# A change to a kernel

A Trainium2 kernel in raw Bass. Each change is traced through the code before it is run; then its result is given, and at the end why.

## The inputs

From the reference program:

~~~python
D_MODEL = 1024
BATCH = 1
SEQ = 256
DEPTH = 2
N_MIXERS = 4
EPS = 1e-6
MACARON_W = 0.5
D_FF = 2816
ROPE_BASE = 10000.0
REL_BUCKETS = 32
REL_MAX_DIST = 128
MLA_HEADS = 16
MLA_Q_RANK = 384
MLA_KV_RANK = 256
MLA_NOPE = 64
MLA_ROPE = 32
MLA_V = 64
MLA_Q_BLOCK = 128
RWKV_HEAD = 64
RWKV_HEADS = D_MODEL // RWKV_HEAD
RWKV_DECAY_LORA = 64
RWKV_A_LORA = 64
RWKV_GATE_LORA = 160
RWKV_GN_EPS = 64e-5
MOBA_HEADS = 16
MOBA_HEAD_DIM = D_MODEL // MOBA_HEADS
MOBA_BLOCK = 256
MOBA_TOPK = 3
MOBA_Q_CHUNK = 32
RET_HEADS = 4
RET_DK = D_MODEL // RET_HEADS
RET_DV = 2 * D_MODEL // RET_HEADS
RET_CHUNK = 128
RET_GN_EPS = 1e-5
DEPTH_2 = 1
CTX_LEN = 256
GRID_W = 64
MIX_WIDTH = D_MODEL
HY_WIDTH = MIX_WIDTH // 2
HG_WIDTH = MIX_WIDTH - HY_WIDTH
HG_HEADS = 4
HG_HEAD_DIM = HG_WIDTH // HG_HEADS
HY_ORDER = 2
HY_SHORT = 3
HY_BANDS = 16
HY_POS_DIM = 2 * HY_BANDS + 1
HY_FILTER_HIDDEN = 64
HY_DECAY_TARGET = 1e-2
HY_FAST_DECAY = 0.3
HY_SLOW_DECAY = 1.5
HY_WINDOW_SHIFT = 0.05
def setup_inputs(seed=0):
    out = dict(first_inputs(seed))
    for name, value in second_inputs(seed + 1).items():
        if name != "x":
            out[name + "_2"] = value
    return out
def setup_inputs(seed=0):
    import zlib
    import numpy as np
    out = dict(_drawn_inputs(seed))
    spreads = {}
    factors = {'mla_q_norm': 4.717,
     'rwkv_wd1': 4.492,
     'rwkv_wd2': 4.583,
     'rwkv_a0': 3.289,
     'rwkv_gn_b': 6.034,
     'ctx_2': 8.0,
     'c_ctx_2': 8.0,
     'norm1_g_2': 2.968,
     'hy_conv_b_2': 6.742,
     'hy_pos_b1_2': 3.593,
     'hy_freq1_2': 8.0,
     'hy_freq2_2': 8.0,
     'hy_norm_g_2': 4.83,
     'hg_lb_2': 6.098,
     'hg_norm_g_2': 6.924,
     'norm2_g_2': 5.123}
    for name, (base, spread) in spreads.items():
        noise = np.random.default_rng([zlib.crc32(name.encode()), seed]).standard_normal(out[name].shape)
        drawn = base * np.exp(spread * noise) if base else spread * noise
        out[name] = jnp.asarray(drawn.astype(out[name].dtype))
    for name, factor in factors.items():
        out[name] = (out[name] * factor).astype(out[name].dtype)
    return out
~~~

## The kernel

This version passes the check below. Parts that the changes do not touch are left out, as marked.

~~~python
from contextlib import ExitStack
import numpy as np
import concourse.bass as bass
from concourse import mybir
P = 128
D = 1024
KT = D // P
T = 256
TT = T // P
FF = 2816
FG = 256
NG = FF // FG
# ... lines 13 to 16 left out
EPS = 1e-6
HEADS = 16
NOPE, ROPE = 64, 32
QK = NOPE + ROPE
HD = 64
# ... lines 22 to 33 left out
SEQ_MOE = 52
PER_EXPERT = 24
ADA_FIRST = 2
N_MODS = 72 + 72 + 48
# ... lines 38 to 43 left out
def layout(sizes):
    at, out = 0, {}
# ... lines 46 to 121 left out
    first, last = np.log(1e-2) / 1.5, np.log(1e-2) / 0.3
    deltas = np.abs(np.linspace(first, last, HYW, dtype=np.float32))
    window = np.exp(-pos[:, None].astype(np.float64) * deltas[None, :]) + 0.05
    both = np.stack([window, window], 1)
# ... lines 126 to 148 left out
def lay_out(i):
# ... lines 150 to 174 left out
    out["c_rows"] = np.broadcast_to(np.concatenate([np.asarray(i[k]).reshape(1, D) for k in ("c", "c_2", "c_ctx_2")], 1),
                                    (P, 3 * D))
    ada = np.concatenate([np.asarray(i["ada_w"])[0].T, np.asarray(i["ada_w"])[1].T, np.asarray(i["ada_w_2"])[0].T])
    out["ada"] = ada.reshape(-1, 2, P, D).transpose(0, 2, 1, 3).reshape(-1, P, 2 * D)
# ... lines 179 to 181 left out
    out["ffn_down"] = np.asarray(i["ffn_w_out"]).reshape(NFFN * NG, 2, P, D).transpose(0, 2, 1, 3).reshape(NFFN * NG, P, SLOT)
# ... lines 183 to 188 left out
    ukv = np.concatenate([ukv[:, :, :NOPE].reshape(256, D), ukv[:, :, NOPE:].reshape(256, D)], 1)
# ... lines 190 to 192 left out
    low[0, :, :D] = k_major(dw)
    low[0, :64, D:] = np.asarray(i["rwkv_wd2"])[0]
    low[1, :, :KT * 160] = k_major(np.asarray(i["rwkv_wg1"])[0])
    low[2, :64, :D] = np.asarray(i["rwkv_wa2"])[0]
    low[2, :, D:] = np.asarray(i["rwkv_wg2"])[0][:P]
    low[3, :32, :D] = np.asarray(i["rwkv_wg2"])[0][P:]
# ... lines 199 to 204 left out
    out["w2"] = np.asarray(i["exp_w2_2"])[0].reshape(NE * 8, 2, P, D)
# ... lines 206 to 212 left out
def build(nc, a, out):
    with ExitStack() as ctx:
# ... lines 215 to 217 left out
        def sem(name):
            if name not in sems:
                sems[name] = ctx.enter_context(nc.semaphore(name))
            return sems[name]
# ... lines 222 to 227 left out
        mods = sb("mods", N_MODS)
        cmods = sb("cmods", 16)
        dots = sb("dots", 16)
        coef = sb("coef", 64)
        rstd = sb("rstd", T)
# ... lines 233 to 239 left out
        ADA0 = FFN0 - NADA * SLOT - 3 * D
        gate_w, up_w, down_w = (arena[:, FFN0 + i * SLOT:FFN0 + (i + 1) * SLOT] for i in range(3))
        c_rows = arena[:, FFN0 - 3 * D:FFN0]
        ps = ctx.enter_context(nc.psum_tensor("ps", [P, 8, 512], F32))
        def v(name, i=0, n=1):
            o, _ = VEC[name]
            return vec[:, o + i:o + i + n]
        def k(name, i=0, n=None):
            o, m = CON[name]
            return con[:, o + i:o + i + (m if n is None else n)]
# ... lines 250 to 254 left out
        x3, h3, sq3 = (tiles(t[:, :]) for t in (xT, hT, sq))
        gate3, up3 = tiles(gate_w[:, :], FG), tiles(up_w[:, :], FG)
        down3 = tiles(down_w[:, :], D)
        sil3, hid3 = tiles(sil[:, :]), tiles(hid[:, :])
        ident, ones, blk = k("ident"), k("ones"), k("blk")
# ... lines 260 to 262 left out
        def ada_slot(j):
            return tiles(ar(ADA0 + j * SLOT, SLOT), D)
        def acc(m):
# ... lines 266 to 271 stand in the diff
            return ap.unsqueeze(1).to_broadcast([ap.shape[0], n, ap.shape[1]])
        m_c = tiles(ar(0, 6 * T))
        m_q = tiles(ar(1536, HEADS * T))
        m_k = tiles(ar(5632, HEADS * T))
        m_v = tiles(ar(9728, TT * D), D)
# ... lines 277 to 282 left out
        m_o = h3
# ... lines 284 to 335 left out
        ctx3 = tiles(ar(B1 + 6144, 2048))
        hc3 = tiles(ar(B1 + 17408, 2048))
        mix3 = h3
# ... lines 339 to 344 left out
        e_h = tiles(ar(0, TT * D), D)
# ... lines 346 to 363 left out
        o_row = tiles(ar(23024, TT * D), D)
# ... lines 365 to 391 left out
        def _(sp):
            for dst, name in ((con, "con"), (vec, "vec"), (xT, "xT")):
                sp.dma_start(dst[:, :], a[name]).then_inc(sem("start_landed"), 16)
            sp.dma_start(c_rows, a["c_rows"]).then_inc(sem("start_landed"), 16)
            def ada_round(r, wait):
                for j in range(NADA):
                    if wait:
                        sp.wait_ge(sem("ada_used"), 4 * r - 3 + j)
                    sp.dma_start(ada_slot(j).rearrange("p a b -> p (a b)"), a["ada"][4 * r + j, :, :]) \
                        .then_inc(sem(f"ada_landed{j}"), 16)
            def ffn(n):
                with sp.Fori(0, NG) as g:
                    t = g + NG * n
                    sp.wait_ge(sem("gate_used"), t + 1)
                    sp.dma_start(gate_w[:, :], a["ffn_gate"][t, :, :]).then_inc(sem("gate_landed"), 16)
                    sp.wait_ge(sem("gate_up_ready"), 2 * t + 1)
                    sp.dma_start(up_w[:, :], a["ffn_up"][t, :, :]).then_inc(sem("up_landed"), 16)
                    sp.wait_ge(sem("down_used"), t + 1)
                    sp.dma_start(down_w[:, :], a["ffn_down"][t, :, :]).then_inc(sem("down_landed"), 16)
                    if n < 2:
                        ada_round(t + ADA_FIRST, True)
            def load(seq):
                if seq >= NRING:
                    name, n = slot_done(seq - NRING)
                    sp.wait_ge(sem(name), n)
                sp.dma_start(slot(seq), a["ring_w"][seq, :, :]).then_inc(sem(f"ring_landed{seq % NRING}"), 16)
            def expert_load(e, j):
                dst = slot(SEQ_MOE + j)
                if j < 8:
                    d = sp.dma_start(dst, a["w1"][8 * e + j, :, :])
                elif j < 16:
                    d = sp.dma_start(dst, a["w3"][8 * e + (j - 8), :, :])
                else:
                    d = sp.dma_start(tiles(dst, D), a["w2"][8 * e + (j - 16), :, :, :].rearrange("t p n -> p t n"))
# ... lines 426 to 430 left out
                load(seq)
            ffn(1)
# ... lines 433 to 439 stand in the diff
            for seq in range(SEQ_B2, SEQ_B2 + NRING):
                load(seq)
            sp.wait_ge(sem("filter_done"), 2)
            sp.dma_start(ctx3.rearrange("p a b -> p (a b)"), a["ctxT"]).then_inc(sem("ctx_landed"), 16)
            for seq in range(SEQ_B2 + NRING, SEQ_MOE):
                load(seq)
# ... lines 446 to 452 stand in the diff
                    sp.wait_ge(sem("moe_slot"), PER_EXPERT * e + (j - NRING + 1))
                    expert_load(e, j)
                for j in range(NRING):
                    sp.wait_ge(sem("moe_slot"), PER_EXPERT * e + (PER_EXPERT - NRING + j + 1))
                    expert_load(e + 1, j)
            for j in range(NRING, PER_EXPERT):
                sp.wait_ge(sem("moe_slot"), PER_EXPERT * (NE - 1) + j - NRING + 1)
                expert_load(NE - 1, j)
            sp.wait_ge(sem("row_ready"), 1)
            sp.dma_start(out.rearrange("(t p) n -> p t n", p=P), o_row).then_inc(sem("out_stored"), 16)
            sp.wait_ge(sem("out_stored"), 16)
        @block.tensor
        def _(pe):
            mm, tr = nc.tensor.matmul, nc.tensor.transpose
# ... lines 467 to 476 stand in the diff
                    if b < len(signals):
# ... lines 478 to 493 stand in the diff
                            last.then_inc(sem("gate_used"), 1)
                        else:
                            pe.wait_ge(sem("up_landed"), 16 * t + 16)
                        for kt in range(KT):
                            last = mm(ps[:, ft, T:2 * T], up3[:, kt, ft * P:(ft + 1) * P], h3[:, kt, :],
# ... lines 499 to 501 left out
                    for ft in range(2):
                        pe.wait_ge(sem("hid_ready"), 2 * t + ft + 1)
                        for m in range(KT):
                            last = mm(acc(m), down3[:, ft, m * P:(m + 1) * P], hid3[:, ft, :],
                                      start=False, stop=True, skip_group_check=True)
                    last.then_inc(sem("down_used"), 1)
            def k_outer(out_of, seq0, rhs3, done):
                for kt in range(KT):
                    if kt % 2 == 0:
                        landed(seq0 + kt // 2)
                    for m in range(KT):
                        last = mm(out_of(m), slot(seq0 + kt // 2)[:, (kt % 2) * D + m * P:(kt % 2) * D + (m + 1) * P],
                                  rhs3[:, kt, :], start=(kt == 0 and m % 2 == 0), stop=kt == KT - 1,
                                  skip_group_check=True)
# ... lines 516 to 526 stand in the diff
                pe.wait_ge(sem("mla_c"), 4)
                for o, k0, k1 in ((0, 0, 3), (T, 3, 5)):
                    for kt in range(k0, k1):
                        last = mm(ps[:, 3, o:o + T], ones, sq3[:, kt, :], start=kt == k0, stop=kt == k1 - 1)
# ... lines 531 to 550 left out
                for i in range(4):
                    tt, hb = i // 2, i % 2
                    for kt in range(2):
                        last = mm(ps[:, 4 + i, :], m_c[:, 3 + kt, tt * P:(tt + 1) * P],
                                  slot(6 + kt)[:, D + hb * 512:D + (hb + 1) * 512], start=kt == 0, stop=kt == 1)
# ... lines 556 to 593 left out
                k_outer(acc, 8, m_o, "proj_slot")
# ... lines 595 to 600 left out
            def rwkv():
# ... lines 602 to 617 left out
                for m in range(KT):
                    last = mm(half(0, m), slot(12)[0:64, D + m * P:D + (m + 1) * P], hid3[0:64, 0, :], start=True, stop=True)
# ... lines 620 to 629 left out
                for m in range(KT):
                    mm(half(0, m), slot(14)[:, D + m * P:D + (m + 1) * P], sil3[:, 0, :], start=True, stop=False)
# ... lines 632 to 651 left out
                for p, (name, left, right) in enumerate(c_first):
                    for c in range(NCH):
                        cut = slice(c * CH, (c + 1) * CH)
                        if p >= 2:
                            n = {2: 0, 3: 1, 5: 2, 7: 3}.get(p)
                            if n is None:
# ... lines 658 to 660 left out
                        heads((4 * p + c) % 8, left[:, :, cut], k("i64") if right is None else right[:, :, cut]) \
# ... lines 662 to 702 left out
                            pe.wait_ge(sem("rw_y"), c - 2)
                        heads(5 + (c - 1) % 2, c_ab[c - 1], k("i64")).then_inc(sem("rw_out"), 1)
                pe.wait_ge(sem("rwkv_y"), 1)
# ... lines 706 to 712 stand in the diff
                mm(ps[0:64, 1, 0:T], f_pos[0:64, 64:128], f_in[0:64, 0, 0:T], start=True, stop=True) \
                    .then_inc(sem("filter_mm"), 1)
                pe.wait_ge(sem("filter_sin"), 2)
# ... lines 716 to 719 left out
                for o in range(2):
                    pe.wait_ge(sem("filter_abs"), o + 1)
                    for n in range(4):
                        last = mm(ps[:, o, :], ones, sq[:, n * HYW:(n + 1) * HYW], start=n == 0, stop=n == 3)
                    last.then_inc(sem("filter_l1"), 1)
                cos, sin, cosq = bigt("cos", T), bigt("sin", T), bigt("cosq", P)
                for o in range(2):
# ... lines 727 to 729 left out
                    for ft in range(2):
                        for tt in range(TT):
                            mm(ps[:, 2 + ft, :], cos[:, tt, ft * P:(ft + 1) * P], f_sum[:, tt, :], start=tt == 0, stop=tt == 1)
                        for tt in range(TT):
                            mm(ps[:, 4 + ft, :], sin[:, tt, ft * P:(ft + 1) * P], f_dif[:, tt, :], start=tt == 0, stop=tt == 1)
                    for tt in range(TT):
# ... lines 736 to 745 stand in the diff
                        pe.wait_ge(sem("b2_evac"), u - 6)
                    w = tiles(slot(SEQ_B2 + s), 256)
                    for j in range(2):
                        o = ps[:, u % 7, j * T:(j + 1) * T]
                        for kt in range(KT):
                            if what == "i":
                                last = mm(o, src[:, kt, j * P:(j + 1) * P], w[:, kt, :], start=kt == 0, stop=kt == KT - 1)
                            else:
                                last = mm(o, w[:, kt, j * P:(j + 1) * P], src[:, kt, :], start=kt == 0, stop=kt == KT - 1)
                    last.then_inc(sem("b2_unit"), 1)
            def hgrn():
# ... lines 757 to 808 left out
                for b in range(2):
                    last = mm(ps[:, 4 + b, :], ones, sq[:, b * 512:(b + 1) * 512], start=True, stop=True)
                last.then_inc(sem("hg_out"), 1)
            def hyena():
# ... lines 813 to 819 left out
                for o in range(2):
# ... lines 821 to 824 left out
                    for ft in range(2):
                        for b, table in ((0, cos), (2, sinq)):
                            for tt in range(TT):
                                u = y_t[:, tt, 0:HYW] if o == 0 else y_z[:, tt, :]
                                last = mm(ps[:, b + ft, :], table[:, tt, ft * P:(ft + 1) * P], u, start=tt == 0, stop=tt == 1)
# ... lines 830 to 841 left out
                    last.then_inc(sem("hy_back"), 1)
                pe.wait_ge(sem("hy_mixed"), 4)
# ... lines 844 to 852 stand in the diff
                    for kt in range(KT):
                        last = mm(ps[:, 4, tt * NE:(tt + 1) * NE], h3[:, kt, tt * P:(tt + 1) * P], v("rw", kt * NE, NE),
# ... lines 855 to 879 left out
            def experts():
                open_banks(4)
                with pe.Fori(0, NE) as e:
# ... lines 883 to 899 left out
                    for j in range(8):
                        w = weights(16 + j)
                        for t2 in range(2):
                            n, i = (2 * j + t2) // 4, (2 * j + t2) % 4
                            for nn in range(2):
                                q = 64 * nn + 32 * t2
                                last = mm(ps[q:q + 32, 3, :], e_hT[:, i, 32 * n:32 * n + 32],
                                          w[:, t2 * D + nn * 512:t2 * D + (nn + 1) * 512],
# ... lines 908 to 919 left out
            norm(0)
            ffn(0, 1)
            norm(1)
            mla()
            norm(2)
            ffn(1, 3)
            norm(3)
            ffn(2, 4)
            norm(4)
            rwkv()
            norm(5)
            ffn(3, 6)
            filters()
            norm(6)
            norm(7)
            norm(8)
            b2_in()
            hgrn()
            hyena()
            norm(9)
# ... lines 940 to 948 stand in the diff
        def _(act):
            f = nc.scalar.activation
            def copy(dst, src):
                return f(dst, src, ACT.Copy)
            def two(ap):
                return ap.rearrange("p b (h t) -> p (b h) t", t=T)
            n_root = [0]
            def root(buf):
# ... lines 957 to 970 stand in the diff
                    for ft in range(2):
                        act.wait_ge(sem("gate_up_ready"), 2 * t + ft + 2)
                        f(sil3[:, ft, :], ps[:, ft, 0:T], ACT.Silu).then_inc(sem("silu_ready"), 1)
            def mla():
# ... lines 975 to 979 left out
                f(sq3[:, 0:5, :], m_c[:, 0:5, :], ACT.Square).then_inc(sem("mla_c"), 1)
# ... lines 981 to 990 left out
                for b in range(4):
# ... lines 992 to 995 left out
                    for hh in range(4):
                        f(m_p0[:, hh, :], ps[:, s, hh * P:(hh + 1) * P], ACT.Exp, bias=st[:, 8 + hh:9 + hh],
                          scale=QK ** -0.5, accum_out=st[:, 16 + hh:17 + hh]).then_inc(sem("mla_exp"), 1)
                        f(m_p1[:, hh, :], half(s + 1, hh), ACT.Exp, bias=st[:, 12 + hh:13 + hh],
                          scale=QK ** -0.5, accum_out=st[:, 20 + hh:21 + hh]).then_inc(sem("mla_exp"), 1)
# ... lines 1001 to 1007 left out
            def rwkv():
# ... lines 1009 to 1016 left out
                for n, (dst, bias) in enumerate(((r_w, "w0"), (r_a, "a0"))):
                    act.wait_ge(sem("rwkv_low2"), n + 1)
                    for m in range(KT):
                        last = f(dst[:, m, :], half(0, m), ACT.Sigmoid, bias=v(bias, m))
# ... lines 1021 to 1028 left out
                for m in range(KT):
                    last = f(r_x[:, m, :], half(0, m), ACT.Copy, scale=v("k_k", m))
# ... lines 1031 to 1034 left out
                f(sq3, r_x, ACT.Square).then_inc(sem("rwkv_kk2"), 1)
                root(sq3)
# ... lines 1037 to 1039 left out
                f(r_e2, r_g, ACT.Exp, scale=-1.0).then_inc(sem("rwkv_E"), 1)
                act.wait_ge(sem("rwkv_Gp"), 1)
                f(r_e3, r_w, ACT.Exp).then_inc(sem("rwkv_E"), 1)
                for p, (name, left, right) in enumerate(c_first):
                    if right is None:
# ... lines 1045 to 1074 left out
            def b2_in():
                for u, (s, what, context) in enumerate(B2_UNITS):
                    act.wait_ge(sem("b2_unit"), u + 1)
                    src = ps[:, u % 7, :]
                    src2 = src.rearrange("p (h t) -> p h t", t=T)
# ... lines 1080 to 1092 left out
            def hgrn():
# ... lines 1094 to 1104 left out
                f(sq3[:, 0:4, :], g_F[:, 0], ACT.Square).then_inc(sem("hg_os"), 1)
                root(g_F[:, 1])
            def hyena():
                act.wait_ge(sem("hg_mixed"), 1)
                for m in range(12):
                    f(y_c[:, m, :], hy_p[:, m, :], ACT.Identity, scale=v("conv_w", 12 + m), bias=v("conv_b", m)) \
# ... lines 1111 to 1115 left out
                for tt in range(TT):
                    f(sq[:, tt * HYW:(tt + 1) * HYW], y_m[:, tt, :], ACT.Square, accum_out=small[:, 208 + tt:209 + tt]) \
                        .then_inc(sem("hy_square"), 1)
                root(small[:, 208:210])
                for m in range(4):
                    act.wait_ge(sem("hy_back"), m + 1)
                    f(mix3[:, m, :], ps[:, m, 0:T], ACT.Copy, scale=v("hy_norm_g", m)).then_inc(sem("hy_mixed"), 1)
# ... lines 1123 to 1135 left out
            def experts():
                with act.Fori(0, NE) as e:
                    act.wait_ge(sem("moe_slot"), PER_EXPERT * e + 8)
                    f(e_s, ps[:, 0, :], ACT.Silu).then_inc(sem("moe_silu"), 1)
                    act.wait_ge(sem("moe_turned"), e + 1)
                    copy(e_hT, ps[:, 2, :].rearrange("p (i c) -> p i c", c=P)).then_inc(sem("moe_hT"), 1)
                    act.wait_ge(sem("moe_slot"), PER_EXPERT * e + PER_EXPERT)
# ... lines 1143 to 1170 stand in the diff
            act.wait_ge(sem("row_turned"), 1)
            copy(o_row, ps[:, 0:4, :].rearrange("p (t b) c -> p t (b c)", t=TT)).then_inc(sem("row_ready"), 1)
# ... lines 1173 to 1179 stand in the diff
        @block.vector
        def _(dve):
            n_order = [0]
            def done(ins):
                n_order[0] += 1
                ins.then_inc(sem("dve_order"), 1)
                dve.wait_ge(sem("dve_order"), n_order[0])
            tt_, ts, stt, cp = (nc.vector.tensor_tensor, nc.vector.tensor_scalar, nc.vector.scalar_tensor_tensor,
# ... lines 1188 to 1191 left out
            n_root = [0]
            def inverse_root(ins, buf):
                n_root[0] += 1
# ... lines 1195 to 1219 stand in the diff
                                                   1.0, 0.0, ALU.mult, ALU.add, dots[:, col:col + 1]).then_inc(sem(done_sem), 1)
                dve.wait_ge(sem("ada_kept"), r)
                for j in range(NADA):
                    dve.wait_ge(sem(f"ada_landed{j}"), 16 * r + 16)
                    w = ada_slot(j)
                    if context:
                        dve.wait_ge(sem("ada_context"), 9 * (r - 18) + 2 * j)
                        for i in range(2):
                            dot(w[:, i, :], 2, 8 + 2 * j + i, i, ar(0, 2 * D), "ada_context")
# ... lines 1229 to 1234 left out
                cp(mods[:, bass.ds(8 * r, 8)], dots[:, 0:8]).then_inc(sem("ada_kept"), 1)
                if context:
                    dve.wait_ge(sem("ada_context"), 9 * (r - 18) + 8)
                    cp(cmods[:, bass.ds(8 * (r - 18), 8)], dots[:, 8:16]).then_inc(sem("ada_context"), 1)
            def hidden(t):
                for ft in range(2):
                    dve.wait_ge(sem("silu_ready"), 2 * t + ft + 1)
                    tt_(hid3[:, ft, :], sil3[:, ft, :], ps[:, ft, T:2 * T], ALU.mult).then_inc(sem("hid_ready"), 1)
            def ffn(n):
                for lo, hi, row, context in {0: [(0, NG, 0, False)], 1: [(0, 5, 0, False), (5, 7, 1, True), (7, NG, 1, False)]} \
# ... lines 1245 to 1250 left out
                    with dve.Fori(lo, hi) as g:
                        t = g + NG * n
                        hidden(t)
                        if row is not None:
# ... lines 1255 to 1257 left out
            def ada_bias(lo, hi, kept):
                dve.wait_ge(sem("ada_kept"), kept)
                done(tt_(mods[:, lo:hi], mods[:, lo:hi], v("ada_b", lo, hi - lo), ALU.add))
# ... lines 1261 to 1263 left out
            def mla():
                dve.wait_ge(sem("mla_in"), 7)
                r2 = m_rope
                done(ts(r2[:, 0, :], ps[:, 3, 0:T], 1.0 / 384, EPS, ALU.mult, ALU.add))
                inverse_root(ts(r2[:, 1, :], ps[:, 3, T:2 * T], 1.0 / 256, EPS, ALU.mult, ALU.add), r2)
                for m in range(5):
                    g = v("q_norm", m) if m < 3 else v("kv_norm", m - 3)
                    last = stt(out=m_c[:, m, :], in0=m_c[:, m, :], scalar=g, in1=r2[:, 0 if m < 3 else 1, :],
# ... lines 1272 to 1278 left out
                cp(m_k[64:96, 1:HEADS, :], bcm(m_k[64:96, 0, :], HEADS - 1)).then_inc(sem("mla_k_rope"), 1)
                for b in range(8):
                    dve.wait_ge(sem("mla_q"), b + 1)
                    q, src = m_q[:, 2 * b:2 * b + 2, :], ps[:, b, :].rearrange("p (h t) -> p h t", t=T)
                    done(tt_(q[64:96], src[64:96], bcm(rope[64:96, :], 2), ALU.mult))
                    done(tt_(m_rope[64:96], src[96:128], bcm(rope[96:128, :], 2), ALU.mult))
# ... lines 1285 to 1289 left out
                for b in range(4):
# ... lines 1291 to 1293 left out
                    done(tt_(s0, s0, bcm(k("causal"), 4), ALU.add))
                    done(tt_(s1[:, :, P:T], s1[:, :, P:T], bcm(k("causal"), 4), ALU.add))
                    done(red(st[:, 0:4], s0, AXX, ALU.max))
                    done(red(st[:, 4:8], s1, AXX, ALU.max))
                    ts(st[:, 8:16], st[:, 0:8], -(QK ** -0.5), None, ALU.mult).then_inc(sem("mla_max"), 1)
# ... lines 1299 to 1302 left out
                    dve.wait_ge(sem("mla_turned"), b + 1)
                    cp(m_t1, s0).then_inc(sem("mla_t1"), 1)
# ... lines 1305 to 1311 stand in the diff
                for n, part in enumerate((3, 4, 5, 0, 1, 2)):
                    dst = r_b if n % 2 else r_g
# ... lines 1314 to 1319 left out
                    for m in range(KT):
                        last = stt(out=dst[:, m, :], in0=r_x[:, m, :], scalar=v("mu", 8 * part + m), in1=h3[:, m, :],
# ... lines 1322 to 1324 left out
                done(ts(r_w, r_w, -float(np.exp(-0.5)), None, ALU.mult))
                dve.wait_ge(sem("rwkv_rkv"), 2)
                for m in range(KT):
                    last = ts(r_g[:, m, :], r_a[:, m, :], -1.0, v("k_a", m), ALU.add, ALU.mult)
                done(last)
                done(stt(out=r_k, in0=r_g, scalar=1.0, in1=r_k, op0=ALU.add, op1=ALU.mult))
                dve.wait_ge(sem("rwkv_rkv"), 3)
                for m in range(KT):
                    last = stt(out=r_b[:, m, :], in0=r_r[:, m, :], scalar=v("r_k", m), in1=r_k[:, m, :],
# ... lines 1334 to 1342 left out
                ts(sq3, two(ps[:, 0:4, :]), 1e-24, None, ALU.max).then_inc(sem("root_in"), 1)
                dve.wait_ge(sem("root_out"), n_root[0])
                nc.vector.reciprocal(sq3, sq3)
# ... lines 1346 to 1350 left out
                done(tt_(r_x, r_x, sq3, ALU.mult))
                done(tt_(r_a, r_a, r_x, ALU.mult))
                dve.wait_ge(sem("rwkv_E"), 3)
                stt(out=r_x, in0=r_x, scalar=-1.0, in1=r_e3, op0=ALU.mult, op1=ALU.mult)
# ... lines 1355 to 1359 left out
                for p, (name, left, right) in enumerate(c_first):
                    if right is not None:
                        for c in range(NCH):
                            src = heads((4 * p + c) % 8)
                            n += 1
                            dve.wait_ge(sem("rw_first"), 4 * p + c + 1)
                            if name == "m":
                                nc.vector.copy_predicated(c_t[c], bcm(low[:, 0:HD], KT), src).then_inc(sem("rw_first_d"), 1)
                                dve.wait_ge(sem("rw_first_d"), n)
                                nc.vector.copy_predicated(c_tt[c], bcm(up[:, 0:HD], KT), c_ab[c]).then_inc(sem("rw_T"), 1)
                            else:
                                dst = {"ab": c_ab, "ak": c_ak, "rb": c_rb, "rk": c_rk}[name][c]
                                tt_(dst, src, bcm(k("before" if name in ("ab", "ak") else "upto"), KT), ALU.mult) \
                                    .then_inc(sem("rw_first_d"), 1)
                for lev in range(1, 6):
                    for c in range(NCH):
                        dve.wait_ge(sem("rw_Z"), 4 * (lev - 1) + c + 1)
                        dve.wait_ge(sem("rw_T"), 4 * (lev - 1) + c + 1)
                        at = slice(lev * HD, (lev + 1) * HD)
                        if lev < 5:
                            nc.vector.copy_predicated(c_t[c], bcm(low[:, at], KT), heads(c))
                        nc.vector.copy_predicated(c_tt[c], bcm(up[:, at], KT), heads(4 + c)).then_inc(sem("rw_T"), 1)
                for c in range(NCH):
# ... lines 1383 to 1392 left out
                    done(ts(st[:, 0:8], st[:, 0:8], 1.0 / HD, None, ALU.mult))
# ... lines 1394 to 1396 left out
                    inverse_root(ts(st[:, 8:16], st[:, 8:16], 1.0 / HD, GN_EPS, ALU.mult, ALU.add), st[:, 8:16])
# ... lines 1398 to 1404 left out
            def filters():
# ... lines 1406 to 1419 left out
                for n, (b, fr) in enumerate((("pos_b1", "freq1"), ("pos_b2", "freq2"))):
# ... lines 1421 to 1426 left out
                    ts(arg, arg, 3.1415925, -3.1415925, ALU.min, ALU.max).then_inc(sem("filter_arg"), 1)
# ... lines 1428 to 1435 left out
                for o in range(2):
# ... lines 1437 to 1439 left out
                    rn, bias = f_rn[:, o, :], f_bias[:, o, :]
# ... lines 1441 to 1444 left out
                    tt_(f_B[o], ps[:, 4:6, :], bcm(rn, 2), ALU.mult).then_inc(sem("filter_done"), 1)
# ... lines 1446 to 1453 left out
            def hgrn():
# ... lines 1455 to 1467 left out
                ts(g_q, g_q, float(P) ** -0.5, None, ALU.mult).then_inc(sem("hg_gates"), 1)
# ... lines 1469 to 1472 left out
                for lev in range(NLEV + 2):
# ... lines 1474 to 1497 left out
                    if lev <= NLEV:
                        dve.wait_ge(sem("hg_level"), lev + 1)
                        for d in range(2):
                            for tt in range(TT):
                                src = ps[:, 4 * (lev % 2) + 2 * d + tt, :].rearrange("p (h s) -> p h s", s=P)
# ... lines 1503 to 1510 left out
                inverse_root(ts(r, two(ps[:, 4:6, :]), 1.0 / P, EPS, ALU.mult, ALU.add), r)
                done(stt(out=o, in0=o, scalar=v("hg_norm_g"), in1=r, op0=ALU.mult, op1=ALU.mult))
                tt_(mix3[:, 4:8, :], o, g_g, ALU.mult).then_inc(sem("hg_mixed"), 1)
            def hyena():
                rows = T // GRID
                for m in range(12):
# ... lines 1517 to 1519 left out
                    done(stt(out=y[:, :, 1:GRID], in0=p_[:, :, 0:GRID - 1], scalar=v("conv_w", m), in1=y[:, :, 1:GRID],
                             op0=ALU.mult, op1=ALU.add))
                    last = stt(out=y[:, :, 0:GRID - 1], in0=p_[:, :, 1:GRID], scalar=v("conv_w", 24 + m),
                               in1=y[:, :, 0:GRID - 1], op0=ALU.mult, op1=ALU.add)
                last.then_inc(sem("hy_conv"), 1)
                for o in range(2):
                    dve.wait_ge(sem("hy_u"), o + 1)
                    tmp = sq[:, 1024:1536]
                    for ft in range(2):
                        uc, us = ps[:, ft, :], ps[:, 2 + ft, :]
                        A, B, Dd = f_A[o][:, ft, :], f_B[o][:, ft, :], (f_D[o] if ft == 0 else f_A[o][:, 1, :])
                        done(tt_(y_cc[:, ft, :], uc, A, ALU.mult))
                        done(tt_(tmp, us, B, ALU.mult))
                        done(tt_(y_cc[:, ft, :], y_cc[:, ft, :], tmp, ALU.subtract))
                        done(tt_(y_ss[:, ft, :], uc, B, ALU.mult))
                        done(tt_(tmp, us, Dd, ALU.mult))
                        last = tt_(y_ss[:, ft, :], y_ss[:, ft, :], tmp, ALU.add)
# ... lines 1537 to 1542 left out
                inverse_root(ts(small[:, 208:210], small[:, 208:210], 1.0 / HYW, EPS, ALU.mult, ALU.add), small[:, 208:210])
                tt_(y_m, y_m, bc(small[:, 208:210], HYW), ALU.mult).then_inc(sem("hy_normed"), 1)
            def routing():
# ... lines 1546 to 1556 left out
                for tt in range(TT):
                    done(tt_(e_diag[:, tt * NE:(tt + 1) * NE, :], bcm(ident, NE), bc(e_aff[:, tt, :], P), ALU.mult))
                dve.wait_ge(sem("early_landed"), 16)
                before = n_order[0]
                for e in range(NE):
# ... lines 1562 to 1564 left out
                    for tt in range(TT):
                        cmp = e_cmp[:, 4 * (e % 2) + 2 * tt:4 * (e % 2) + 2 * tt + 2, :]
                        stt(out=cmp[:, 0, :], in0=half(0, e), scalar=e_aff[:, tt, e:e + 1], in1=unit, op0=ALU.is_gt,
                            op1=ALU.mult, accum_out=e_rank[:, tt, e:e + 1])
                        last = stt(out=cmp[:, 1, :], in0=half(0, e), scalar=e_aff[:, tt, e:e + 1], in1=e_early[:, tt, :],
# ... lines 1570 to 1574 left out
                for tt in range(TT):
                    done(tt_(e_sel[:, tt], bcm(k("iota"), NE), bc(e_rank[:, tt, :], CAP), ALU.is_equal))
# ... lines 1577 to 1582 left out
            def experts():
                def tokens(at):
                    cp(e_xe, e_x[:, :, at]).then_inc(sem("moe_x"), 1)
# ... lines 1586 to 1596 left out
                gated(NE - 1)
            def site(layer, s):
                return 72 * layer + 24 * s
# ... lines 1600 to 1606 stand in the diff
            ada_bias(0, 16, ADA_FIRST)
            modulated(0, 0, 0, 0.5)
            with dve.Fori(0, NG) as g:
# ... lines 1610 to 1615 left out
            modulated(1, 0, 1, 1.0)
# ... lines 1617 to 1619 left out
            modulated(2, 0, 2, 0.5)
# ... lines 1621 to 1624 left out
            done(tt_(cmods[:, :], cmods[:, :], v("ada_b", 144, 16), ALU.add))
            modulated(3, 1, 0, 0.5)
            gate_of(site(1, 0) + 16, 0.5)
            ffn(2)
            modulated(4, 1, 1, 1.0)
# ... lines 1630 to 1632 left out
            modulated(5, 1, 2, 0.5)
            gate_of(site(1, 2) + 16, 0.5)
            ffn(3)
# ... lines 1636 to 1656 stand in the diff
    import concourse.bacc as bacc
    from concourse.bass_utils import run_bass_kernel_spmd
    laid = lay_out(inputs)
# ... lines 1660 to 1664 left out
    out = nc.dram_tensor("out_0", (T, D), F32, kind="ExternalOutput").ap()
    build(nc, args, out)
    r = run_bass_kernel_spmd(nc, [arrays], core_ids=[0])
    return r.results[0]["out_0"].reshape(1, T, D)
~~~

## The check

Each version is built for the chip and then run in the instruction-level simulator with its race detector on. The run must end, and the outputs must be finite and agree with the reference within bounds. A version can fail by a data race, a semaphore race, a deadlock, NaN or inf, wrong values, a read of memory that it has not written, or a refusal by the build. The simulator fills memory that was never written with NaN and refuses most reads of bytes that still belong to an earlier tile. The race detector takes semaphore waits and drains, with what follows from them, as order. Queue order serves between TensorE's matmuls and transposes, except in the row-tile case below; on another engine it does not order a compute instruction's write after an earlier compute instruction's read, whatever the distance. It also counts as data races, when nothing orders them, two engines on one PSUM bank and 32-partition quadrant, reads included; two matmuls from different row tiles of one tiling mode into one bank and quadrant; and two Pool instructions in which different Q7 cores both read or both write the same 16 partitions, the cores being counted from each operand's start partition. A wait on an engine's compute instruction covers its earlier compute instructions. Most reads of SBUF or PSUM bytes last written under another tensor's name are refused, padding included.

## Change 1, to the kernel above

~~~diff
--- before.py
+++ after.py
@@ -266,6 +266,8 @@
             return ps[:, 2 + m // 2, (m % 2) * T:(m % 2 + 1) * T]
         def half(bank, m):
             return ps[:, bank + m // 2, (m % 2) * T:(m % 2 + 1) * T]
+        def norm_sums(i):
+            return ps[:, 0 if i == 10 else 7, 0:T]
         def bc(ap, n):
             return ap.unsqueeze(2).to_broadcast([ap.shape[0], ap.shape[1], n])
         def bcm(ap, n):
@@ -433,7 +435,7 @@
             ffn(2)
             for seq in range(SEQ_RWKV, SEQ_B2):
                 load(seq)
-            sp.wait_ge(sem("x_ready"), 5)
+            sp.wait_ge(sem("x_ready"), 5 * KT)
             for dst, name in ((big, "big"), (f_win, "win"), (f_pos, "pos_w"), (f_bias.rearrange("p a b -> p (a b)"), "hy_bias")):
                 sp.dma_start(dst, a[name]).then_inc(sem("filter_landed"), 16)
             ffn(3)
@@ -446,7 +448,7 @@
             for j in range(NRING):
                 sp.wait_ge(sem("proj_slot"), 8 + j + 1)
                 expert_load(0, j)
-            sp.wait_ge(sem("x_ready"), 8)
+            sp.wait_ge(sem("x_ready"), 8 * KT)
             sp.dma_start(e_early.rearrange("p a b -> p (a b)"), a["earlier"]).then_inc(sem("early_landed"), 16)
             with sp.Fori(0, NE - 1) as e:
                 for j in range(NRING, PER_EXPERT):
@@ -467,10 +469,12 @@
             def landed(seq):
                 pe.wait_ge(sem(f"ring_landed{seq % NRING}"), 16 * (seq // NRING + 1))
             def norm(i):
-                pe.wait_ge(sem("squares"), i + 1)
                 for kt in range(KT):
-                    last = mm(ps[:, 7, 0:T], ones, sq3[:, kt, :], start=kt == 0, stop=kt == KT - 1)
+                    pe.wait_ge(sem("squares"), 4 * i + kt // 2 + 1)
+                    last = mm(norm_sums(i), ones, sq3[:, kt, :], start=kt == 0, stop=kt == KT - 1)
                 last.then_inc(sem("norm_sum"), 1)
+            def h_part(i, kt):
+                pe.wait_ge(sem("h_ready"), KT * (i - 1) + kt + 1)
             def open_banks(b0, signals=()):
                 for b in range(4):
                     mm_ = mm(ps[:, b0 + b, :], zeros[:, 0:P], zeros[:, :], start=True, stop=False, skip_group_check=True)
@@ -478,16 +482,16 @@
                         mm_.then_inc(sem(signals[b]), 1)
             def ffn(n, ready):
                 if n > 0:
-                    pe.wait_ge(sem("h_ready"), ready)
+                    h_part(ready, 0)
                     open_banks(2)
-                else:
-                    pe.wait_ge(sem("h_ready"), ready)
                 with pe.Fori(0, NG) as g:
                     t = g + NG * n
                     for ft in range(2):
                         if ft == 0:
                             pe.wait_ge(sem("gate_landed"), 16 * t + 16)
                         for kt in range(KT):
+                            if ft == 0:
+                                h_part(ready, kt)
                             last = mm(ps[:, ft, 0:T], gate3[:, kt, ft * P:(ft + 1) * P], h3[:, kt, :],
                                       start=kt == 0, stop=kt == KT - 1)
                         if ft == 1:
@@ -516,11 +520,12 @@
                     if kt % 2 == 1:
                         last.then_inc(sem(done), 1)
             def mla():
-                pe.wait_ge(sem("h_ready"), 2)
                 for s in range(3):
                     landed(s)
                 for m in range(6):
                     for kt in range(KT):
+                        if m == 0:
+                            h_part(2, kt)
                         last = mm(half(0, m), ring[:, kt * 768 + m * P:kt * 768 + (m + 1) * P], h3[:, kt, :],
                                   start=kt == 0, stop=kt == KT - 1)
                     last.then_inc(sem("mla_in"), 1)
@@ -706,7 +711,7 @@
                 k_outer(acc, 28, r_w, "proj_slot")
             def filters():
                 pe.wait_ge(sem("filter_landed"), 64)
-                pe.wait_ge(sem("x_ready"), 6)
+                pe.wait_ge(sem("x_ready"), 6 * KT)
                 zT = f_win[0:33, WIN["zT"][0]:WIN["zT"][0] + T]
                 mm(ps[0:64, 0, 0:T], f_pos[0:33, 0:64], zT, start=True, stop=True).then_inc(sem("filter_mm"), 1)
                 pe.wait_ge(sem("filter_sin"), 1)
@@ -736,10 +741,10 @@
                         last = mm(ps[:, 6, :], cosq[:, tt, :], f_sum[:, tt, :], start=tt == 0, stop=tt == 1)
                     last.then_inc(sem("filter_freq"), 1)
             def b2_in():
-                pe.wait_ge(sem("h_ready"), 7)
+                h_part(7, KT - 1)
                 for u, (s, what, context) in enumerate(B2_UNITS):
                     if context:
-                        pe.wait_ge(sem("h_ready"), 8)
+                        h_part(8, KT - 1)
                     src = hc3 if context else h3
                     landed(SEQ_B2 + s)
                     if u >= 7:
@@ -844,9 +849,9 @@
                 pe.wait_ge(sem("hg_mixed"), 1)
                 k_outer(acc, 48, mix3, "proj_slot")
             def routing():
-                pe.wait_ge(sem("h_ready"), 9)
                 for tt in range(TT):
                     for kt in range(KT):
+                        h_part(9, kt)
                         last = tr(ps[:, 2 * tt + kt // 4, (kt % 4) * P:(kt % 4 + 1) * P], h3[:, kt, tt * P:(tt + 1) * P], ident)
                 last.then_inc(sem("e_turned"), 1)
                 for tt in range(TT):
@@ -940,9 +945,9 @@
             routing()
             experts()
             norm(10)
-            pe.wait_ge(sem("h_ready"), 10)
             for tt in range(TT):
                 for kt in range(KT):
+                    h_part(10, kt)
                     last = tr(ps[:, 2 * tt + kt // 4, (kt % 4) * P:(kt % 4 + 1) * P], h3[:, kt, tt * P:(tt + 1) * P], ident)
             last.then_inc(sem("row_turned"), 1)
         @block.scalar
@@ -957,14 +962,23 @@
                 n_root[0] += 1
                 act.wait_ge(sem("root_in"), n_root[0])
                 f(buf, buf, ACT.Sqrt).then_inc(sem("root_out"), 1)
-            def squares(i, src):
+            n_shift = [0]
+            def norm(i, ready, src=x3, dst=h3, shift=None):
                 if i >= 1:
                     act.wait_ge(sem("norm_sum"), i)
-                f(sq3, src, ACT.Square).then_inc(sem("squares"), 1)
+                for b in range(4):
+                    if ready is not None:
+                        act.wait_ge(sem("x_ready"), KT * (ready - 1) + 2 * b + 2)
+                    f(sq3[:, 2 * b:2 * b + 2, :], src[:, 2 * b:2 * b + 2, :], ACT.Square).then_inc(sem("squares"), 1)
                 root(rstd[:, :])
-            def norm(i, ready):
-                act.wait_ge(sem("x_ready"), ready)
-                squares(i, x3)
+                if shift is not None:
+                    for m in range(KT):
+                        act.wait_ge(sem("h_scaled"), KT * n_shift[0] + m + 1)
+                        f(dst[:, m, :], dst[:, m, :], ACT.Identity, bias=shift[:, m:m + 1]).then_inc(sem("h_ready"), 1)
+                    n_shift[0] += 1
+            def modulated(i, ready, layer, s):
+                at = 72 * layer + 24 * s
+                norm(i, ready, shift=mods[:, at:at + 8])
             def ffn(n):
                 with act.Fori(0, NG) as g:
                     t = g + NG * n
@@ -1143,28 +1157,28 @@
                     copy(e_y, ps[:, 3, :]).then_inc(sem("moe_y"), 1)
             act.wait_ge(sem("start_landed"), 64)
             f(c_rows, c_rows, ACT.Silu).then_inc(sem("c_ready"), 1)
-            squares(0, x3)
+            modulated(0, None, 0, 0)
             ffn(0)
-            norm(1, 1)
+            modulated(1, 1, 0, 1)
             mla()
-            norm(2, 2)
+            modulated(2, 2, 0, 2)
             ffn(1)
-            norm(3, 3)
+            modulated(3, 3, 1, 0)
             ffn(2)
-            norm(4, 4)
+            modulated(4, 4, 1, 1)
             rwkv()
-            norm(5, 5)
+            modulated(5, 5, 1, 2)
             ffn(3)
             filters()
             act.wait_ge(sem("filter_done"), 2)
             norm(6, 6)
-            norm(7, 7)
+            norm(7, 7, shift=mods[:, 144:152])
             act.wait_ge(sem("ctx_landed"), 16)
-            squares(8, ctx3)
+            norm(8, None, ctx3, hc3, shift=cmods[:, 0:8])
             b2_in()
             hgrn()
             hyena()
-            norm(9, 8)
+            norm(9, 8, shift=mods[:, 144 + 24:144 + 32])
             routing()
             experts()
             norm(10, 9)
@@ -1173,7 +1187,7 @@
         @block.gpsimd
         def _(pool):
             nc.gpsimd.memset(zeros[:, :], 0.0).then_inc(sem("zeros"), 1)
-            pool.wait_ge(sem("h_ready"), 5)
+            pool.wait_ge(sem("h_ready"), 5 * KT)
             for c in range(NCH):
                 for buf in (c_t[c], c_tt[c]):
                     nc.gpsimd.tensor_copy(buf, bcm(k("i64"), KT)).then_inc(sem("rw_ident"), 1)
@@ -1195,25 +1209,20 @@
                 ins.then_inc(sem("root_in"), 1)
                 dve.wait_ge(sem("root_out"), n_root[0])
                 done(nc.vector.reciprocal(buf, buf))
-            def norm(i, src, dst, scale, shift=None, name="h_ready"):
+            def norm(i, src, dst, scale, name="h_scaled"):
                 dve.wait_ge(sem("norm_sum"), i + 1)
-                inverse_root(ts(rstd[:, :], ps[:, 7, 0:T], 1.0 / D, EPS, ALU.mult, ALU.add), rstd[:, :])
-                done(tt_(dst, src, bcm(rstd[:, :], KT), ALU.mult))
+                inverse_root(ts(rstd[:, :], norm_sums(i), 1.0 / D, EPS, ALU.mult, ALU.add), rstd[:, :])
                 for m in range(KT):
-                    if shift is None:
-                        last = ts(dst[:, m, :], dst[:, m, :], scale[:, m:m + 1], None, ALU.mult)
-                    else:
-                        last = ts(dst[:, m, :], dst[:, m, :], scale[:, m:m + 1], shift[:, m:m + 1], ALU.mult, ALU.add)
-                last.then_inc(sem(name), 1)
+                    stt(out=dst[:, m, :], in0=src[:, m, :], scalar=scale[:, m:m + 1], in1=rstd[:, :], op0=ALU.mult, op1=ALU.mult) \
+                        .then_inc(sem(name), 1)
             def scale_of(at, g, src=mods, to=0):
                 done(stt(out=coef[:, to:to + 8], in0=src[:, at:at + 8], scalar=1.0, in1=g, op0=ALU.add, op1=ALU.mult))
             def gate_of(at, factor):
                 done(ts(coef[:, 8:16], mods[:, at:at + 8], factor, None, ALU.mult))
             def residual(src=None):
                 for m in range(KT):
-                    last = stt(out=x3[:, m, :], in0=acc(m) if src is None else src(m), scalar=coef[:, 8 + m:9 + m],
-                               in1=x3[:, m, :], op0=ALU.mult, op1=ALU.add)
-                last.then_inc(sem("x_ready"), 1)
+                    stt(out=x3[:, m, :], in0=acc(m) if src is None else src(m), scalar=coef[:, 8 + m:9 + m],
+                        in1=x3[:, m, :], op0=ALU.mult, op1=ALU.add).then_inc(sem("x_ready"), 1)
             def ada_round(r, row, context=False, junk=sq):
                 def dot(w, which, col, out_at, buf, done_sem):
                     nc.vector.tensor_tensor_reduce(buf[:, out_at * D:(out_at + 1) * D], w, c_rows[:, which * D:(which + 1) * D],
@@ -1305,7 +1314,7 @@
             def heads(bank):
                 return tiles(ps[:, bank, :], HD)
             def rwkv():
-                dve.wait_ge(sem("h_ready"), 5)
+                dve.wait_ge(sem("h_ready"), 5 * KT)
                 nc.vector.memset(sil3[:, 1, :], 0.0).then_inc(sem("zeros"), 1)
                 done(tt_(r_x[:, :, 1:T], h3[:, :, 0:T - 1], h3[:, :, 1:T], ALU.subtract))
                 done(ts(r_x[:, :, 0:1], h3[:, :, 0:1], -1.0, None, ALU.mult))
@@ -1600,7 +1609,7 @@
             def modulated(i, layer, s, factor):
                 at = site(layer, s)
                 scale_of(at + 8, v("norm_g", 8 * (3 * layer + s), 8))
-                norm(i, x3, h3, coef[:, 0:8], mods[:, at:at + 8])
+                norm(i, x3, h3, coef[:, 0:8])
             dve.wait_ge(sem("c_ready"), 1)
             for r in range(ADA_FIRST):
                 ada_round(r, 0, junk=hT)
@@ -1636,21 +1645,21 @@
             filters()
             norm(6, x3, x3, v("final_g", 0, 8), name="x_ready")
             scale_of(144 + 8, v("norm1_g", 0, 8))
-            norm(7, x3, h3, coef[:, 0:8], mods[:, 144:152])
+            norm(7, x3, h3, coef[:, 0:8])
             scale_of(8, v("norm1_g", 0, 8), src=cmods, to=16)
-            norm(8, ctx3, hc3, coef[:, 16:24], cmods[:, 0:8])
+            norm(8, ctx3, hc3, coef[:, 16:24])
             hgrn()
             hyena()
             gate_of(144 + 16, 1.0)
             mixed(2)
             scale_of(144 + 32, v("norm2_g", 0, 8))
-            norm(9, x3, h3, coef[:, 0:8], mods[:, 144 + 24:144 + 32])
+            norm(9, x3, h3, coef[:, 0:8])
             routing()
             experts()
             gate_of(144 + 40, 1.0)
             dve.wait_ge(sem("moe_o"), NE)
             residual(lambda m: half(4, m))
-            norm(10, x3, h3, v("final_g2", 0, 8))
+            norm(10, x3, h3, v("final_g2", 0, 8), name="h_ready")
 INPUTS = ("con", "big", "win", "earlier", "vec", "xT", "ctxT", "c_rows", "ada", "ffn_gate", "ffn_up", "ffn_down",
           "ring_w", "w1", "w3", "w2", "pos_w", "hy_bias")
 def kernel(**inputs):
~~~

### Trace

1. Hunks in diff order.
- `norm_sums(i)`: bank 0 for i=10, otherwise bank 7, columns 0:T.
- SP: the `x_ready` waits 5 and 8 become 40 and 64.
- PE `norm`: it waits on `squares` at 4i+kt//2+1. `h_part(i, kt)` waits on `h_ready` at 8(i-1)+kt+1.
- PE `ffn`, `mla`, `filters`, `b2_in`, `routing` and the last transposes: waits rescaled or split per tile.
- ACT: `squares`/`norm` become one `norm` with four Square pieces, the root, then eight Identity adds of the shift on `h_scaled`, each raising `h_ready`. A `modulated` helper is added.
- Pool: `h_ready` 5 becomes 40.
- DVE `norm`: one `stt` per tile, no shift, raising `h_scaled` by default. `residual` raises `x_ready` per tile.
- DVE `rwkv` waits for 40. The calls lose their shift. Norm 6 names `x_ready`, norm 10 names `h_ready`.

2. `x_ready` count, all from DVE: the residuals of ffn0, mla, ffn1, ffn2, rwkv and ffn3 give 8, 16, 24, 32, 40, 48. Norm 6 gives 56, `mixed(2)` 64, the last residual 72. ACT waits at 8(ready-1)+2b+2: `modulated(1, 1, ...)` waits 2, 4, 6, 8; `norm(6, 6)` waits 42 to 48; `norm(7, 7)` 50 to 56; `norm(9, 8)` 58 to 64; `norm(10, 9)` 66 to 72. Piece b reads tiles 2b and 2b+1, exactly those finished at that count. SP's 40 and 64 and PE's 48 keep the old meanings 5, 8 and 6.

3. `squares` rises by 4 per norm. PE norm 0 waits 1,1,2,2,3,3,4,4; norm 5 waits 21 to 24; norm 10 waits 41 to 44. ACT makes 11 norms, so 44 is reached.

4. `h_scaled` comes from norms 0 to 5, 7, 8 and 9: 72 increments. ACT's `n_shift` runs 0 to 8 over the same norms, waiting 1..8 first and 65..72 last. Norm 6 passes no shift and norm 10 passes no shift, matching their other names. `h_ready` is then 8 per norm: 48 after norm 5, 56 after 7, 64 after 8, 72 after 9, and DVE adds 73 to 80 in norm 10. PE's ready arguments are 1, 2, 3, 4, 6, 7, 8, 9, 10, and rwkv uses 40. All agree.

5. Do two engines raising `h_ready` race? DVE's first increment follows `dve.wait_ge(sem("norm_sum"), 11)`, which follows squares 41 to 44 on ACT, queued after its 72nd increment. PE's waits up to 72 precede its norm 10 matmuls. Every wait has one set of increments that can meet it.

6. Is there a cycle? ACT norm i squares, then waits `root_in`; DVE raises that after `norm_sum` i+1, which PE raises from the squares. DVE then scales, and ACT adds the shift. In norms 7 and 8 ACT finishes shift 7 before the ctx squares; DVE norm 7 needs nothing from norm 8. PE runs norms 6, 7, 8 before `b2_in`, each fed in turn. No cycle.

7. PSUM: PE now writes norm sums while `residual` still reads. Ordinary residuals read `acc(m)`, banks 2 to 5, against bank 7. The last one reads `half(4, m)`, banks 4 to 7; tiles 6 and 7 are in bank 7, and squares 41 is possible at `x_ready` 66, before they are read. Would that collide? `norm_sums(10)` is bank 0, so no. Older readers of bank 0: ACT's `f(e_s, ps[:, 0, :], ACT.Silu)` comes earlier on ACT than its squares, and any DVE reader comes before the residual. Both are covered by the waits.

8. The last transposes write bank 0 for kt 0 to 3, where DVE reads the sum. They wait for `h_ready` 73, raised by a DVE `stt` after that read and after the root round trip. The Trainium skill's PSUM page makes bank and quadrant the unit of collision; these accesses are ordered.

9. Other bank starts. `open_banks(2)` now waits only for the first tile of h. The residual's reads of banks 2 to 5 all precede the root, hence `h_scaled`, hence that tile's `h_ready`. mla's first group in bank 0 and the gate group in bank 0 likewise start after every DVE PSUM read of the norm. `b2_in` uses `u % 7`, never bank 7.

10. Same-engine hazards on DVE: the `stt`s of norm i read `rstd` with no `done`, and norm i+1 rewrites it with `ts`. Does anything order the write after the reads? For 0 to 1, the wait for `norm_sum` 2 follows ACT's squares, queued behind adds that waited for `h_scaled` 8. For 6 to 7, ACT waits for `x_ready` 56, all eight `stt`s. For 7 to 8, ACT squares come after `h_scaled` 56. For 9 to 10, 72. Every pair is ordered through ACT and PE.

11. `coef[:, 0:8]` is read by those `stt`s and rewritten by `scale_of`. Between lies ffn or a mixer, with waits such as `silu_ready` that follow PE's h waits. After norm 7, the next `scale_of` writes 16:24, which is disjoint. `gate_of` writes 8:16 after the norm, whose `norm_sum` wait covers the residual that read them.

12. x3: norm 6 writes x3 tiles in place while ACT squares the finished ones; tiles differ. Norm 6's first write follows `norm_sum` 7, after all earlier square reads. Norm 7 reads x3 on DVE after `norm_sum` 8, ordered through `x_ready`. Later residual writes follow norm reads through the h chain.

13. h3 and hc3: ACT adds tile m only after DVE's write of m. The next DVE write of h3 needs a `norm_sum` following both ACT's adds and PE's uses in PE queue order. DVE rwkv reads h3 after 40, and Pool starts at 40 as before.

14. The shift is now read by ACT from `mods` and `cmods`. `ada_bias` ends in `done` before the norm's `stt`s raise `h_scaled`, so the bias is finished for ACT. Norm 0 reads columns 0:8, while ffn 0's ada rounds start at round 2, column 16. The ada_bias calls for later ranges are partly left out, but DVE already needed those shifts at the same places. cmods is biased before `modulated(3`.

15. sq3: pieces are written earlier than the residual's end. ada_round's `junk=sq` writes precede the residual on DVE, so `x_ready` covers them. PE's reads are covered by `act.wait_ge(sem("norm_sum"), i)`.

16. Legality: `stt` has SBUF inputs from partition 0 and a [P,1] scalar; Identity takes a [P,1] bias, as hyena does. The value (x*scale)*rstd+shift is the old one up to rounding. Unseen lines could hold a stale threshold; none is printed.

17. Weighing: no fault follows from the printed lines. The riskiest access is PE's early norm 10 sum beside the residual's read of bank 7, closed by `return ps[:, 0 if i == 10 else 7, 0:T]`; next is the `rstd` rewrite, closed by the `h_scaled` waits on ACT, and from norm 6 to 7 by its `x_ready` waits. The forecast is a pass.

Verdict before the run: it passes the check (chance of passing: 86 in 100).

### Result

The version passed the check.

## Why change 1 passed

A near version failed with a data race:

~~~text
PsumBankConflict: PSUM bank conflict (core 0): PE WRITE(ps) and the earlier DVE READ(ps) both use PSUM bank 7, partitions 0-31, and nothing orders them: the earlier instruction is DVE instruction #1348 and engine PE is only synchronized with DVE instructions through #1343.
[cut]
~~~

From that version to this one:

~~~diff
--- before.py
+++ after.py
@@ -267,4 +267,6 @@
         def half(bank, m):
             return ps[:, bank + m // 2, (m % 2) * T:(m % 2 + 1) * T]
+        def norm_sums(i):
+            return ps[:, 0 if i == 10 else 7, 0:T]
         def bc(ap, n):
             return ap.unsqueeze(2).to_broadcast([ap.shape[0], ap.shape[1], n])
@@ -470,5 +472,5 @@
                 for kt in range(KT):
                     pe.wait_ge(sem("squares"), 4 * i + kt // 2 + 1)
-                    last = mm(ps[:, 7, 0:T], ones, sq3[:, kt, :], start=kt == 0, stop=kt == KT - 1)
+                    last = mm(norm_sums(i), ones, sq3[:, kt, :], start=kt == 0, stop=kt == KT - 1)
                 last.then_inc(sem("norm_sum"), 1)
             def h_part(i, kt):
@@ -1210,5 +1212,5 @@
             def norm(i, src, dst, scale, name="h_scaled"):
                 dve.wait_ge(sem("norm_sum"), i + 1)
-                inverse_root(ts(rstd[:, :], ps[:, 7, 0:T], 1.0 / D, EPS, ALU.mult, ALU.add), rstd[:, :])
+                inverse_root(ts(rstd[:, :], norm_sums(i), 1.0 / D, EPS, ALU.mult, ALU.add), rstd[:, :])
                 for m in range(KT):
                     stt(out=dst[:, m, :], in0=src[:, m, :], scalar=scale[:, m:m + 1], in1=rstd[:, :], op0=ALU.mult, op1=ALU.mult) \
~~~

The weak point is norm 10. The last residual reads `half(4, m)`, banks 4 to 7, so tiles 6 and 7 come from bank 7. ACT may square the first pair once `x_ready` reaches 8·8+2 = 66, that is after tiles 0 and 1. PE waits only for `squares` 41 before its first norm matmul, so it can write while DVE still has tiles 2 to 7 to read. In the near version that matmul wrote `ps[:, 7, 0:T]`. The message fits: PE was synchronized through DVE #1343 and the read was #1348, five later, likely tile 1 and tile 6.

`return ps[:, 0 if i == 10 else 7, 0:T]` moves this sum to bank 0, which the residual never reads. Bank 0's printed earlier readers come before the squares on ACT or before the residual on DVE. The transposes that write bank 0 next wait for `h_ready` 73, raised after DVE's read of the sum. The other residuals read `acc(m)`, banks 2 to 5, so bank 7 stays safe for them.

The old kernel was protected by one `x_ready` increment after the whole residual. The deciding rule, from the check and the PSUM page, is that two engines in one bank and quadrant need an order, reads included.

On a chip. No chip run of this version is shown, and a pass in the simulator leaves that open.

The trace in hindsight. The forecast was right. Step 7 decided it: `x_ready` 66, tiles 6 and 7 in bank 7, sum in bank 0, as the near run confirms. Step 13 is false in "The next DVE write of h3 needs a `norm_sum`": after norm 7 the next printed DVE write to those bytes is `tt_(mix3[:, 4:8, :], o, g_g, ALU.mult)`, since `mix3 = h3`, and it comes before any norm 9 sum. Its order runs through the b2 and hgrn semaphores, partly left out; the pass settles it for the checker. Step 15 is too broad in "PE's reads are covered by `act.wait_ge(sem("norm_sum"), i)`": that wait covers the previous norm's own matmuls, but mla's later `mm(ps[:, 3, o:o + T], ones, sq3[:, kt, :], ...)` follows norm 1's sum, so its order before norm 2's squares comes from DVE's reads of those sums and the `x_ready` increments of the residual. The counts for `squares` (44), `h_scaled` (72) and `h_ready` (80) recount correctly. Step 14 rested partly on left-out `ada_bias` calls, and step 16 on unseen thresholds; the pass closes both for the checker.

To carry over. When a wait for a whole residual is split per tile, list the PSUM banks that the unfinished tiles still read and compare them with the bank that the early consumer writes, for each call separately, because one call may use a different bank map.
